# A change to a kernel

A Trainium2 kernel in raw Bass for eight cores. Each change is traced through the code before it is run; then its result is given, and at the end why.

## The inputs

From the reference program:

~~~python
D_MODEL = 1024
BATCH = 8
SEQ = 4096
DEPTH = 1
PLE_DIM = 256
D_FF = 2816
D_MIX = D_MODEL
CHUNK = 128
GM_HEADS = 4
GM_HEAD_DIM = 128
GM_WIDTH = GM_HEADS * GM_HEAD_DIM
SB_HEADS = 8
SB_HEAD_DIM = 64
SB_WIDTH = SB_HEADS * SB_HEAD_DIM
SB_BLOCK = 128
MIX_IN_WIDTH = 2 * GM_WIDTH + 3 * SB_WIDTH
EPS = 1e-6
kernel_name = "hybrid_gmlp_stickbreaking_macaron_block"
def setup_inputs(seed: int = 0) -> dict:
    key = jax.random.key(seed)
    ks = jax.random.split(key, 18)
    f32 = jnp.float32
    def nrm(k, shape, fan_in):
        return jax.random.normal(k, shape, f32) * (fan_in ** -0.5)
    def gain(k, shape):
        return jnp.ones(shape, f32) + 0.05 * jax.random.normal(k, shape, f32)
    return {
        "x": jax.random.normal(ks[0], (BATCH, SEQ, D_MODEL), f32),
        "p": jax.random.normal(ks[1], (DEPTH, BATCH, SEQ, PLE_DIM), f32),
        "ffn1_norm": gain(ks[2], (DEPTH, D_MODEL)),
        "ffn1_w_in": nrm(ks[3], (DEPTH, D_MODEL, 2 * D_FF), D_MODEL),
        "ffn1_w_out": nrm(ks[4], (DEPTH, D_FF, D_MODEL), D_FF),
        "mix_norm": gain(ks[5], (DEPTH, D_MODEL)),
        "w_mix_in": nrm(ks[6], (DEPTH, D_MODEL, MIX_IN_WIDTH), D_MODEL),
        "gmlp_v_norm": gain(ks[7], (DEPTH, GM_WIDTH)),
        "gmlp_w_s": nrm(ks[8], (DEPTH, GM_HEADS, CHUNK, CHUNK), CHUNK),
        "gmlp_b": jnp.ones((DEPTH, GM_HEADS, CHUNK), f32) + 0.1 * jax.random.normal(ks[9], (DEPTH, GM_HEADS, CHUNK), f32),
        "w_mix_out": nrm(ks[10], (DEPTH, D_MIX, D_MODEL), D_MIX),
        "ffn2_norm": gain(ks[11], (DEPTH, D_MODEL)),
        "ffn2_w_in": nrm(ks[12], (DEPTH, D_MODEL, 2 * D_FF), D_MODEL),
        "ffn2_w_out": nrm(ks[13], (DEPTH, D_FF, D_MODEL), D_FF),
        "ple_norm": gain(ks[14], (DEPTH, D_MODEL)),
        "ple_w_gate": nrm(ks[15], (DEPTH, D_MODEL, D_MODEL), D_MODEL),
        "ple_w_proj": nrm(ks[16], (DEPTH, PLE_DIM, D_MODEL), PLE_DIM),
        "final_norm": gain(ks[17], (D_MODEL,)),
    }
~~~

## The kernel

This version passes the check below. Parts that the changes do not touch are left out, as marked.

~~~python
import numpy as np
import concourse.bass as bass
import concourse.mybir as mybir
from concourse.bass_utils import run_bass_kernel_spmd
F32 = mybir.dt.float32
BF16 = mybir.dt.bfloat16
AF = mybir.ActivationFunctionType
ALU = mybir.AluOpType
D = 1024
DFF = 2816
NFF = DFF // 128
T = 512
EPS = 1e-6
RING = 12
NP = 4
NA = 3
NKV = 3
EARLY = 0.94
ENGS = ("pe", "act", "dve", "pool", "sp")
class Res:
    __slots__ = ("name", "w", "r")
    def __init__(self, name):
        self.name = name
        self.w = None
        self.r = {}
class Op:
    __slots__ = ("eng", "seq", "fn", "waits", "needed", "dma", "val")
class Sched:
    def __init__(self):
        self.q = {e: [] for e in ENGS}
        self.ncomp = {e: 0 for e in ENGS}
        self.obs = {e: {} for e in ENGS}
        self.dma_cnt = {}
    def op(self, eng, fn, reads=(), writes=(), dma=None, extra=()):
        o = Op()
        o.eng = eng
        o.fn = fn
        o.dma = dma
        o.needed = False
        o.val = 0
        waits = {}
        obs = self.obs[eng]
        def need(p):
            if p.dma is None:
                key = p.eng
                if p.eng == eng and eng == "pe" and dma is None:
                    return
            else:
                key = "dma:" + p.dma
            if obs.get(key, 0) >= p.seq:
                return
            cur = waits.get(key)
            if cur is None or cur.seq < p.seq:
                waits[key] = p
        for r in reads:
            if r.w is not None:
                need(r.w)
        for w in writes:
            if w.w is not None:
                need(w.w)
            for p in w.r.values():
                need(p)
        for p in extra:
            need(p)
        for key, p in waits.items():
            obs[key] = p.seq
            p.needed = True
        o.waits = list(waits.values())
        if dma is None:
            self.ncomp[eng] += 1
            o.seq = self.ncomp[eng]
            key = eng
        else:
            self.dma_cnt[dma] = self.dma_cnt.get(dma, 0) + 1
            o.seq = self.dma_cnt[dma]
            key = "dma:" + dma
        for r in reads:
            cur = r.r.get(key)
            if cur is None or cur.seq < o.seq:
                r.r[key] = o
        for w in writes:
            w.w = o
            w.r = {}
        self.q[eng].append(o)
        return o
    def emit(self, nc, block):
        sems = {e: nc.alloc_semaphore("s_" + e) for e in ENGS}
        dsems = {c: nc.alloc_semaphore("d_" + c) for c in self.dma_cnt}
# ... lines 89 to 94 left out
        def runner(ename):
            def f(eng):
                for o in self.q[ename]:
                    for p in o.waits:
                        if p.dma is None:
                            eng.wait_ge(sems[p.eng], p.val)
                        else:
                            eng.wait_ge(dsems[p.dma], 16 * p.seq)
                    ins = o.fn(eng)
                    if o.dma is not None:
# ... lines 105 to 113 left out
class Buf:
    __slots__ = ("ap", "res", "chan")
    def __init__(self, ap, res, chan=None):
        self.ap = ap
        self.res = res if isinstance(res, list) else [res]
        self.chan = chan
def f_mm(out, lhsT, rhs, start, stop, skip=False):
    if skip:
        return lambda e: e.matmul(out, lhsT, rhs, start=start, stop=stop, skip_group_check=True)
    return lambda e: e.matmul(out, lhsT, rhs, start=start, stop=stop)
def f_act(out, in_, func, bias=None, scale=None, accum_out=None):
    kw = {}
    if bias is not None:
        kw["bias"] = bias
    if scale is not None:
        kw["scale"] = scale
    if accum_out is not None:
        kw["accum_out"] = accum_out
    return lambda e: e.activation(out, in_, func, **kw)
def f_copy(out, in_):
    return lambda e: e.tensor_copy(out, in_)
def f_acopy(out, in_):
    return lambda e: e.activation(out, in_, AF.Copy)
def f_tt(out, in0, in1, op):
    return lambda e: e.tensor_tensor(out, in0, in1, op)
def f_ts(out, in0, s1, s2, op0, op1=None):
    if op1 is None:
        return lambda e: e.tensor_scalar(out, in0, s1, None, op0)
    return lambda e: e.tensor_scalar(out, in0, s1, s2, op0, op1)
def f_stt(out, in0, scalar, in1, op0, op1):
    return lambda e: e.scalar_tensor_tensor(out, in0, scalar, in1, op0, op1)
def f_scan(out, in0, in1, init, op0, op1):
    return lambda e: e.tensor_tensor_scan(out, in0, in1, init, op0, op1)
def f_dmat(out, in_):
    return lambda e: e.dma_start_transpose(out=out, in_=in_)
def f_memset(ap, v):
    return lambda e: e.memset(ap, v)
def f_dma(out, in_):
    return lambda e: e.dma_start(out=out, in_=in_)
def tile_unit_order():
# ... lines 154 to 168 left out
    for kp in range(4):
# ... lines 170 to 172 left out
    for kc in range(4):
        order.append(("mi_k", kc))
    for kp in range(4):
# ... lines 176 to 188 left out
def build(NT, interleave_on=True):
    nc = bass.Bass("TRN2", target_bir_lowering=False)
    S_TOK = NT * T
    def din(name, shape):
        return nc.dram_tensor(name, shape, F32, kind="ExternalInput").ap()
    order = tile_unit_order()
    NU = len(order)
    xT_d = din("xT", [D, S_TOK])
    pT_d = din("pT", [256, S_TOK])
# ... lines 198 to 203 left out
    outT_d = nc.dram_tensor("outT", [D, S_TOK], F32, kind="ExternalOutput").ap()
    uidx = {u: i for i, u in enumerate(order)}
    wscr = nc.dram_tensor("wscr", [NU, 128, 1024], BF16).ap()
    hscr = nc.dram_tensor("hscr", [NT, D, T], F32).ap()
    kvscr = nc.dram_tensor("kvscr", [NT, 128, 4096], BF16).ap()
    off = [(nc.sbuf_base + 63) // 64 * 64]
    top = nc.sbuf_top
    def salloc(name, shape, dtype, at=None):
        esz = 4 if dtype == F32 else 2
        n = 1
        for s in shape[1:]:
            n *= s
        nbytes = n * esz
        if at is None:
            o = off[0]
            off[0] += (nbytes + 63) // 64 * 64
            assert off[0] <= top, "SBUF overflow %d > %d" % (off[0], top)
        else:
            o = at
        return nc.alloc_sbuf_tensor_at(name, shape, dtype, offset=o), o
    scanm, _ = salloc("scanm", [128, 640], BF16)
    ones_bf, _ = salloc("ones_bf", [128, 128], BF16)
    ones_bf = ones_bf[:, :]
    g32, _ = salloc("g32", [128, 40], F32)
    gvg, _ = salloc("gvg", [128, 512], F32)
    bbc, _ = salloc("bbc", [128, 4, 128], F32)
    wsT, _ = salloc("wsT", [128, 4, 128], BF16)
    ssq, _ = salloc("ssq", [128, 4], F32)
    rs1, _ = salloc("rs1", [128, 4], F32)
    junk, _ = salloc("junk", [128, 4], F32)
    biasc, _ = salloc("biasc", [128, 4], F32)
    kvcur, _ = salloc("kvcur", [128, 4, 1024], BF16)
# ... lines 236 to 238 left out
    xnT, _ = salloc("xnT", [128, 8, T], BF16)
    gmo = [salloc("gmo%d" % i, [128, 4, T], BF16)[0] for i in range(2)]
    sbo, _ = salloc("sbo", [128, 4, T], BF16)
    pT, _ = salloc("pT", [128, 2, T], BF16)
    hid, scr_off = salloc("hid", [128, NFF, T], BF16)
    efb = [salloc("ef%d" % i, [128, T], F32)[0] for i in range(2)]
    upb = [salloc("up%d" % i, [128, T], F32)[0] for i in range(2)]
    sqb = [salloc("sq%d" % i, [128, T], BF16)[0] for i in range(8)]
    rrb = [salloc("rr%d" % i, [128, T], F32)[0] for i in range(2)]
    stp = [salloc("stp%d" % i, [128, T], F32)[0] for i in range(2)]
    ring = [salloc("ring%d" % i, [128, 1024], BF16)[0] for i in range(RING)]
    Pb = [salloc("P%d" % i, [128, 2, T + 1], F32)[0] for i in range(NP)]
    Ab = [salloc("A%d" % i, [128, 2, T], BF16)[0] for i in range(NA)]
    ATb = [salloc("AT%d" % i, [128, 8, T], BF16)[0] for i in range(2)]
    cst = salloc("cst", [128, 768], F32, at=scr_off)[0]
    wsm = salloc("wsm", [128, 4, 128], F32, at=scr_off + 4096)[0]
    scr_res = [Res("scr%d" % i) for i in range(NFF)]
    guT = salloc("guT", [128, 4, T], BF16, at=scr_off)[0]
    guT_res = [scr_res[i] for i in range(4)]
    gvn = salloc("gvn", [128, 4, T], BF16, at=scr_off + 4096)[0]
    gvn_res = [scr_res[4 + i] for i in range(4)]
    print("SBUF used %d of %d" % (off[0], top))
    zp = [nc.alloc_psum_tensor("zp%d" % i, [128, 1024], F32) for i in range(2)]
    hbank = [nc.alloc_psum_tensor("bank%d" % i, [128, 512], F32) for i in range(4, 8)]
    banks = [zp[0][:, 0:512], zp[0][:, 512:1024], zp[1][:, 0:512], zp[1][:, 512:1024]] + [b[:, :] for b in hbank]
    bank_res = [Res("bank%d" % i) for i in range(8)]
    R_const = Res("const")
    R_g = Res("g32")
    hT_resb = [[Res("hT%d_%d" % (i, k)) for k in range(8)] for i in range(3)]
    xnT_res = [Res("xnT%d" % k) for k in range(8)]
    gmo_res = [[Res("gmo%d_%d" % (i, k)) for k in range(4)] for i in range(2)]
    sbo_res = [Res("sbo%d" % k) for k in range(4)]
    qTb_res = [[Res("qT%d_%d" % (i, k)) for k in range(4)] for i in range(2)]
    kvcur_res = [Res("kvcur%d" % k) for k in range(4)]
    kvb_res = [Res("kvb%d" % k) for k in range(NKV)]
    kvscr_res = [Res("kvscr%d" % t) for t in range(NT)]
    hscr_res = [[Res("hscr%d_%d" % (t, g)) for g in range(4)] for t in range(NT)]
    P_res = [Res("P%d" % i) for i in range(NP)]
    A_res = [Res("A%d" % i) for i in range(NA)]
    AT_res = [[Res("AT%d_%d" % (i, b)) for b in range(4)] for i in range(2)]
    pT_res = [Res("pT%d" % k) for k in range(2)]
    ef_res = [Res("ef%d" % i) for i in range(2)]
    up_res = [Res("up%d" % i) for i in range(2)]
    sq_res = [Res("sq%d" % i) for i in range(8)]
    rr_res = [Res("rr%d" % i) for i in range(2)]
    stp_res = [Res("stp%d" % i) for i in range(2)]
    ring_res = [Res("ring%d" % i) for i in range(RING)]
    ssq_res = Res("ssq")
    rs1_res = Res("rs1")
    junk_res = Res("junk")
    misc_res = Res("misc")
    wscr_res = [Res("wscr%d" % i) for i in range(NU)]
    class DrySched:
        def op(self, *a, **k):
            return None
    class DryRing:
        def __init__(self):
            self.stream = []
        def get(self, u):
            self.stream.append(u)
            return Buf(ring[0], ring_res[0])
    counts = {}
    def program(S, rg, dry):
        class BankPool:
            def __init__(self, ids):
                self.ids = ids
                self.i = 0
            def next(self):
                b = self.ids[self.i % len(self.ids)]
                self.i += 1
                return Buf(banks[b], bank_res[b])
        allbanks = BankPool(list(range(8)))
        pools = {}
        pools["side"] = BankPool([5, 6, 7])
        def emit_copy(eng, out, in_, reads, writes):
            if eng == "act":
                S.op("act", f_acopy(out, in_), reads=reads, writes=writes)
            else:
                S.op(eng, f_copy(out, in_), reads=reads, writes=writes)
        S.op("sp", f_dma(cst[:, :], cst_d[:, :]), writes=scr_res[0:4], dma="c0")
        S.op("sp", f_dma(g32[:, :], norms_d[:, :]), writes=[R_g], dma="c1")
        S.op("sp", f_dma(gvg[:, :], gvn_d.partition_broadcast(128)), writes=[misc_res], dma="c2")
        S.op("sp", f_dma(bbc[:, :, :].rearrange("p h t -> p (h t)"), gb_d.partition_broadcast(128)), writes=[misc_res], dma="c3")
        S.op("sp", f_dma(wsm[:, :, :], gws_d[:, :, :]), writes=scr_res[4:6], dma="c4")
        S.op("dve", f_memset(ones_bf, 1.0), writes=[R_const])
        S.op("dve", f_memset(biasc[:, 0:1], 1024.0 * EPS), writes=[R_const])
        S.op("dve", f_memset(biasc[:, 1:2], 512.0 * EPS), writes=[R_const])
        S.op("dve", f_memset(biasc[:, 2:4], 1.0), writes=[R_const])
        S.op("dve", f_copy(scanm[:, :], cst[:, 128:768]), reads=scr_res[0:4], writes=[R_const])
        S.op("dve", f_ts(g32[:, :], g32[:, :], 32.0, None, ALU.mult), reads=[R_g], writes=[R_g])
        S.op("dve", f_ts(gvg[:, :], gvg[:, :], float(np.sqrt(512.0)), None, ALU.mult), reads=[misc_res], writes=[misc_res])
        for h in range(4):
            S.op("dve", f_tt(wsT[:, h, :], wsm[:, h, :], cst[:, 0:128], ALU.mult), reads=scr_res[0:6], writes=[misc_res])
        rr_i = [0]
        def square(hb, k):
            S.op("act", f_act(sqb[k][:, :], hTb[hb][:, k, :], AF.Square), reads=[hT_resb[hb][k]], writes=[sq_res[k]])
        def warm_ln():
            S.op("act", f_act(junk[:, 0:1], biasc[:, 2:3], AF.Ln), reads=[R_const], writes=[junk_res])
# ... lines 337 to 345 left out
        def norm_apply(ni, hb, k, r, out, out_res):
            S.op("dve", f_stt(out, hTb[hb][:, k, :], g32[:, ni * 8 + k:ni * 8 + k + 1], rrb[r][:, :], ALU.mult, ALU.mult),
                 reads=[hT_resb[hb][k], rr_res[r], R_g], writes=[out_res])
        def norm(ni, hb, bp, r=None):
            if r is None:
                r = norm_scale(bp)
            for k in range(8):
                norm_apply(ni, hb, k, r, xnT[:, k, :], xnT_res[k])
        def proj_group(us, src, src_res, bp):
            ws = [rg.get(u) for u in us]
            bks = [bp.next() for _ in us]
            for k in range(8):
                for w, bk in zip(ws, bks):
                    S.op("pe", f_mm(bk.ap, w.ap[:, k * 128:(k + 1) * 128], src[:, k, :], k == 0, k == 7),
                         reads=w.res + [src_res[k]], writes=bk.res)
            return bks
        pending = []
        def step_pending():
            if pending:
                try:
                    next(pending[0])
                except StopIteration:
                    pending.pop(0)
        def proj8(w, src, src_res, bank):
            for k in range(8):
                S.op("pe", f_mm(bank.ap, w.ap[:, k * 128:(k + 1) * 128], src[:, k, :], k == 0, k == 7),
                     reads=w.res + [src_res[k]], writes=bank.res)
        def ffn_gen(fi, ni, hb, bp, r=None):
            hT = hTb[hb]
            hT_res = hT_resb[hb]
            norm(ni, hb, bp, r)
            yield
            first = proj_group([("in", fi, 0, 0), ("in", fi, 0, 1), ("in", fi, 1, 0)], xnT, xnT_res, bp)
            yield
            for c in range(NFF):
                if c == 0:
                    bg, bu = first[0], first[1]
                else:
                    if c == 1:
                        bg = first[2]
                    else:
                        wg = rg.get(("in", fi, c, 0))
                        bg = bp.next()
                        proj8(wg, xnT, xnT_res, bg)
                        yield
                    wu = rg.get(("in", fi, c, 1))
                    bu = bp.next()
                    proj8(wu, xnT, xnT_res, bu)
                i = c % 2
                ef = efb[i][:, :]
                er = [ef_res[i]]
                S.op("act", f_act(ef, bg.ap, AF.Sigmoid), reads=bg.res, writes=er)
                S.op("dve", f_tt(ef, ef, bg.ap, ALU.mult), reads=er + bg.res, writes=er)
                S.op("act", f_acopy(upb[i][:, :], bu.ap), reads=bu.res, writes=[up_res[i]])
                S.op("pool", f_tt(hid[:, c, :], ef, upb[i][:, :], ALU.mult), reads=er + [up_res[i]], writes=[scr_res[c]])
                step_pending()
                yield
            while pending:
                step_pending()
            for j in range(8):
                by = bp.next()
                for piece in range(3):
                    w = rg.get(("out", fi, j, piece))
                    c0 = piece * 8
                    c1 = min(c0 + 8, NFF)
                    for c in range(c0, c1):
                        ci = c - c0
                        S.op("pe", f_mm(by.ap, w.ap[:, ci * 128:(ci + 1) * 128], hid[:, c, :], c == 0, c == NFF - 1),
                             reads=w.res + [scr_res[c]], writes=by.res)
                    if piece < 2:
                        yield
                S.op("dve", f_stt(hT[:, j, :], by.ap, 0.5, hT[:, j, :], ALU.mult, ALU.add), reads=by.res + [hT_res[j]], writes=[hT_res[j]])
                if j == 7:
                    warm_ln()
                square(hb, j)
                if j < 7:
                    yield
        def hbuf(t):
            return 0 if t == 0 else 1 if t % 2 else 2
        def load_x(ti):
            hb = hbuf(ti)
            for g in range(4):
                S.op("sp", f_dma(hTb[hb][:, 2 * g:2 * g + 2, :],
                                 xT_d[g * 256:(g + 1) * 256, ti * T:(ti + 1) * T].rearrange("(k p) t -> p k t", p=128)),
                     writes=[hT_resb[hb][2 * g], hT_resb[hb][2 * g + 1]], dma="x%d_%d" % (hb, g))
        def h_pieces(ti, g):
            return hscr[ti, g * 256:(g + 1) * 256, :].rearrange("(k p) t -> p k t", p=128)
        def spill_h(ti):
            hb = hbuf(ti)
            for g in range(4):
                S.op("sp", f_dma(h_pieces(ti, g), hTb[hb][:, 2 * g:2 * g + 2, :]),
                     reads=[hT_resb[hb][2 * g], hT_resb[hb][2 * g + 1]], writes=[hscr_res[ti][g]], dma="hs%d_%d" % (hb, g))
        def load_h(ti, hb):
            for g in range(4):
                S.op("sp", f_dma(hTb[hb][:, 2 * g:2 * g + 2, :], h_pieces(ti, g)), reads=[hscr_res[ti][g]],
                     writes=[hT_resb[hb][2 * g], hT_resb[hb][2 * g + 1]], dma="hl%d_%d" % (hb, g))
        def front_gen(ti, bp, r=None):
            for _ in ffn_gen(0, 0, hbuf(ti), bp, r):
                yield
            norm(1, hbuf(ti), bp)
            yield
        def run(gen):
            n = 0
            for _ in gen:
                n += 1
            return n
        def mix_front_gen(ti, nxt, bp):
            qT = qTb[ti % 2]
            qT_res = qTb_res[ti % 2]
            wv = []
            def u_proj(oc):
                w = rg.get(("mi_u", oc))
                bk = bp.next()
                proj8(w, xnT, xnT_res, bk)
                return lambda: S.op("act", f_act(guT[:, oc, :], bk.ap, AF.Gelu), reads=bk.res, writes=[guT_res[oc]])
            def gv_proj(tb):
                if tb == 0:
                    wv.extend(rg.get(("mi_gv", kp)) for kp in range(4))
# ... lines 464 to 468 left out
                def evac():
                    S.op("act", f_act(gvn[:, tb, :], bk.ap, AF.Gelu), reads=bk.res, writes=[gvn_res[tb]])
                    S.op("act", f_act(efb[tb % 2][:, :], gvn[:, tb, :], AF.Square, accum_out=ssq[:, tb:tb + 1]),
                         reads=[gvn_res[tb]], writes=[ef_res[tb % 2], ssq_res])
                return evac
            for grp in ((0, 1, 2), (3, 4, 5), (6, 7)):
                evacs = [u_proj(i) if i < 4 else gv_proj(i - 4) for i in grp]
                for ev in evacs:
                    ev()
                for _ in grp:
                    yield
            for qc in range(4):
                w = rg.get(("mi_q", qc))
                bk = bp.next()
                proj8(w, xnT, xnT_res, bk)
# ... lines 484 to 487 left out
            S.op("act", f_act(rs1[:, 0:4], ssq[:, 0:4], AF.Ln, bias=biasc[:, 1:2]), reads=[ssq_res, R_const], writes=[rs1_res])
            S.op("act", f_act(rs1[:, 0:4], rs1[:, 0:4], AF.Exp, scale=-0.5), reads=[rs1_res], writes=[rs1_res])
            pre_r.append(norm_scale(bp))
            for tb in range(4):
                S.op("dve", f_stt(gvn[:, tb, :], gvn[:, tb, :], rs1[:, tb:tb + 1], gvg[:, :], ALU.mult, ALU.mult),
                     reads=[gvn_res[tb], rs1_res, misc_res], writes=[gvn_res[tb]])
            yield
            for kc in range(4):
                w = rg.get(("mi_k", kc))
                bk = bp.next()
                proj8(w, xnT, xnT_res, bk)
                emit_copy("act", kvcur[:, kc, 0:512], bk.ap, bk.res, [kvcur_res[kc]])
                yield
            wv = [rg.get(("mi_v", kp)) for kp in range(4)]
            for tb in range(4):
                bk = bp.next()
                for k in range(8):
                    w = wv[k // 2]
                    S.op("pe", f_mm(bk.ap, xnT[:, k, tb * 128:(tb + 1) * 128], w.ap[:, (k % 2) * 512:(k % 2 + 1) * 512], k == 0, k == 7),
                         reads=w.res + [xnT_res[k]], writes=bk.res)
                emit_copy("act", kvcur[:, :, 512 + tb * 128:640 + tb * 128], bk.ap.rearrange("p (h d) -> p h d", h=4), bk.res, kvcur_res)
                yield
            if ti + 1 < NT:
                S.op("sp", f_dma(kvscr[ti, :, :], kvcur[:, :, :].rearrange("p h c -> p (h c)")), reads=kvcur_res, writes=[kvscr_res[ti]], dma="ks")
            for h in range(4):
                bk = bp.next()
                for tb in range(4):
                    S.op("pe", f_mm(bk.ap[:, tb * 128:(tb + 1) * 128], gvn[:, tb, h * 128:(h + 1) * 128], wsT[:, h, :], tb == 0, tb == 3),
                         reads=[gvn_res[tb], misc_res], writes=bk.res)
                ef = efb[h % 2]
                S.op("dve", f_tt(ef[:, :].rearrange("p (b t) -> p b t", b=4), bk.ap.rearrange("p (b t) -> p b t", b=4),
                                 bbc[:, h:h + 1, :].broadcast_to([128, 4, 128]), ALU.add),
                     reads=bk.res + [misc_res], writes=[ef_res[h % 2]])
                S.op("dve", f_tt(gmo[ti % 2][:, h, :], ef[:, :], guT[:, h, :], ALU.mult),
                     reads=[ef_res[h % 2], guT_res[h]], writes=[gmo_res[ti % 2][h]])
                yield
        def attention_gen(ti):
            qT = qTb[ti % 2]
            qT_res = qTb_res[ti % 2]
            items = [(hp, c) for hp in range(4) for c in range(ti, -1, -1)]
            NI = len(items)
            N = 4 * NI
            avb = Buf(banks[4], bank_res[4])
            kvs = {}
            kvn = [0]
            old = [m for m in range(NI) if items[m][1] < ti]
            def kv_load(q):
                if q >= len(old):
                    return
                m = old[q]
# ... lines 538 to 546 left out
            nextq = [NKV]
            def width(n):
                m, b = divmod(n, 4)
                return (b + 1) * 128 if items[m][1] == ti else T
            def carry(n):
# ... lines 552 to 555 left out
                else:
                    w0 = T - width(n - 4)
                    j = (n - 4) % NP
                    S.op("act", f_acopy(Pb[i][:, :, T:T + 1], Pb[j][:, :, w0:w0 + 1]), reads=[P_res[j]], writes=[P_res[i]])
            def s1(n):
                m, b = divmod(n, 4)
                hp, c = items[m]
                w0 = T - width(n)
                kv, kvr = kvs[m]
                z = zp[n % 2]
                zr = [bank_res[2 * (n % 2)], bank_res[2 * (n % 2) + 1]]
                for h in range(2):
                    S.op("pe", f_mm(z[:, h * T + w0:(h + 1) * T], qT[h * 64:(h + 1) * 64, hp, b * 128:(b + 1) * 128],
                                    kv[h * 64:(h + 1) * 64, 0:T - w0], True, True),
                         reads=kvr + [qT_res[hp]], writes=[zr[h]])
                zz = z[:, :].rearrange("p (h c) -> p h c", h=2)[:, :, w0:T]
                S.op("act", f_act(zz, zz, AF.Sigmoid, scale=-1.0), reads=zr, writes=zr)
            def s2(n):
                m, b = divmod(n, 4)
                w0 = T - width(n)
                z = zp[n % 2]
                i = n % NP
                P = Pb[i]
                for h in range(2):
                    if w0 + 128 <= T and items[m][1] == ti:
                        mk = scanm[:, 640 - (T - w0):640]
                    else:
                        mk = scanm[:, 0:T]
                    S.op("dve", f_scan(P[:, h, w0:T][:, ::-1], z[:, h * T + w0:(h + 1) * T][:, ::-1], mk[:, ::-1],
                                       P[:, h, T:T + 1], ALU.mult, ALU.max),
                         reads=[bank_res[2 * (n % 2) + h], P_res[i], R_const], writes=[P_res[i]])
                S.op("pool", f_tt(Ab[n % NA][:, :, 0:T - w0], P[:, :, w0 + 1:T + 1], P[:, :, w0:T], ALU.subtract),
                     reads=[P_res[i]], writes=[A_res[n % NA]])
            def s3(n):
                m, b = divmod(n, 4)
                w = width(n)
                A = Ab[n % NA]
                AT = ATb[m % 2]
                if w == T:
                    S.op("sp", f_dmat(AT[:, :, b * 128:(b + 1) * 128], A[:, :, :].rearrange("p h c -> p (h c)")),
                         reads=[A_res[n % NA]], writes=[AT_res[m % 2][b]], dma="t%d0" % (n % NA))
                else:
                    for h in range(2):
                        S.op("sp", f_dmat(AT[:, 4 * h:4 * h + b + 1, b * 128:(b + 1) * 128], A[:, h, 0:w]),
                             reads=[A_res[n % NA]], writes=[AT_res[m % 2][b]], dma="t%d%d" % (n % NA, h))
            def s4(m):
                hp, c = items[m]
                kv, kvr = kvs[m]
                AT = ATb[m % 2]
                for j in range(4):
                    t0 = j * 128 if c == ti else 0
                    for h in range(2):
                        S.op("pe", f_mm(avb.ap[h * 64:(h + 1) * 64, t0:T], kv[:, 512 + j * 128 + h * 64:512 + j * 128 + (h + 1) * 64],
                                        AT[:, 4 * h + j, t0:T], c == ti and j == 0, c == 0 and j == 3, skip=True),
                             reads=kvr + AT_res[m % 2], writes=avb.res)
                if c == 0:
                    S.op("dve", f_copy(sbo[:, hp, :], avb.ap), reads=avb.res, writes=[sbo_res[hp]])
                if c < ti:
                    kv_load(nextq[0])
                    nextq[0] += 1
            for n in range(N + 9):
# ... lines 617 to 625 left out
                if 0 <= n - 3 < N:
                    s3(n - 3)
                if n >= 8 and n % 4 == 0 and (n - 8) // 4 < NI:
                    s4((n - 8) // 4)
                yield
        def mix_out(ti):
            hb = hbuf(ti)
            hT = hTb[hb]
            hT_res = hT_resb[hb]
            for j in range(8):
                w = rg.get(("mo", j))
                bk = allbanks.next()
                for k in range(8):
                    src = gmo[ti % 2][:, k, :] if k < 4 else sbo[:, k - 4, :]
                    res = gmo_res[ti % 2][k] if k < 4 else sbo_res[k - 4]
                    S.op("pe", f_mm(bk.ap, w.ap[:, k * 128:(k + 1) * 128], src, k == 0, k == 7), reads=w.res + [res], writes=bk.res)
                S.op("dve", f_tt(hT[:, j, :], bk.ap, hT[:, j, :], ALU.add), reads=bk.res + [hT_res[j]], writes=[hT_res[j]])
            if ti + 1 < NT:
                spill_h(ti)
        def load_p(ti):
            for kk in range(2):
                S.op("sp", f_dma(stp[kk][:, :], pT_d[kk * 128:(kk + 1) * 128, ti * T:(ti + 1) * T]), writes=[stp_res[kk]], dma="p%d" % kk)
        def ple_gen(hb, bp, after):
            hT = hTb[hb]
            hT_res = hT_resb[hb]
            norm(3, hb, bp)
            yield
            first = proj_group([("pg", 0), ("pg", 1)], xnT, xnT_res, bp)
            yield
            for j in range(8):
                if j < 2:
                    bg = first[j]
                else:
                    wgt = rg.get(("pg", j))
                    bg = bp.next()
                    proj8(wgt, xnT, xnT_res, bg)
                    yield
                if j % 4 == 0:
                    w = rg.get(("pp", j // 4))
                bpj = bp.next()
                for kk in range(2):
                    c0 = kk * 512 + (j % 4) * 128
                    S.op("pe", f_mm(bpj.ap, w.ap[:, c0:c0 + 128], pT[:, kk, :], kk == 0, kk == 1), reads=w.res + [pT_res[kk]], writes=bpj.res)
                ef = efb[j % 2][:, :]
                er = [ef_res[j % 2]]
                S.op("act", f_act(ef, bg.ap, AF.Sigmoid), reads=bg.res, writes=er)
                S.op("dve", f_tt(ef, ef, bpj.ap, ALU.mult), reads=er + bpj.res, writes=er)
                S.op("pool", f_tt(hT[:, j, :], hT[:, j, :], ef, ALU.add), reads=er + [hT_res[j]], writes=[hT_res[j]])
                if after is not None and j < 4:
                    square(after, 2 * j)
                    square(after, 2 * j + 1)
                if after is not None and j == 5:
                    pre_r.append(norm_scale(bp))
                yield
        pre_r = []
        out_ops = []
        def final_gen(ti, hb, bp):
            for k in range(8):
                square(hb, k)
                if k % 2:
                    yield
            yield
            r = norm_scale(bp)
            yield
            for g in range(4):
                for k in (2 * g, 2 * g + 1):
                    norm_apply(4, hb, k, r, hTb[hb][:, k, :], hT_resb[hb][k])
                o = S.op("sp", f_dma(outT_d[g * 256:(g + 1) * 256, ti * T:(ti + 1) * T].rearrange("(k p) t -> p k t", p=128),
                                     hTb[hb][:, 2 * g:2 * g + 2, :]), reads=[hT_resb[hb][2 * g], hT_resb[hb][2 * g + 1]], dma="o%d" % g)
                out_ops.append(o)
                yield
        def back_gen(ti, hb, bp, after, r=None):
            load_p(ti)
            for _ in ffn_gen(1, 2, hb, bp, r):
                yield
            for kk in range(2):
                emit_copy("pool", pT[:, kk, :], stp[kk][:, :], [stp_res[kk]], [pT_res[kk]])
            for _ in ple_gen(hb, bp, after):
                yield
            pending.append(final_gen(ti, hb, bp))
        def interleave(key, ga, gb):
            if dry:
                na = run(ga)
                nb = run(gb)
                counts[key] = (na, nb)
                return
            na, nb = counts[key]
            done_b = 0
            for i, _ in enumerate(ga):
                target = int((i + 1) * nb * EARLY / na)
                while done_b < target:
                    next(gb)
                    done_b += 1
            for _ in gb:
                pass
        stages = []
        for ti in range(NT):
            st = []
            if ti + 1 < NT:
                if ti >= 2:
                    st.append(("B", ti - 2, 0))
                st.append(("F", ti + 1, hbuf(ti + 1)))
            else:
                st.append(("B", NT - 3, 0))
                st.append(("B", NT - 2, hbuf(NT - 2)))
            stages.append(st)
        side = pools["side"]
        def load_stage(stage):
            kind, t, hb = stage
            if kind == "F":
                load_x(t)
            else:
                load_h(t, hb)
        def dense_gen(ti):
            st = stages[ti]
            for i, (kind, t, hb) in enumerate(st):
                if kind == "F":
                    for _ in front_gen(t, side, pre_r.pop()):
                        yield
                else:
                    after = None
                    if i + 1 < len(st):
                        after = st[i + 1][2]
                        load_stage(st[i + 1])
                    for _ in back_gen(t, hb, side, after, pre_r.pop()):
                        yield
            if ti + 1 < NT:
                load_stage(stages[ti + 1][0])
                for _ in mix_front_gen(ti + 1, stages[ti + 1][0][2], side):
                    yield
            while pending:
                step_pending()
                yield
# ... lines 759 to 761 left out
        load_x(1)
        run(front_gen(0, allbanks))
        run(mix_front_gen(0, hbuf(1), allbanks))
        for ti in range(NT):
            interleave(("a", ti), attention_gen(ti), dense_gen(ti))
            mix_out(ti)
        last = hbuf(NT - 1)
        for k in range(8):
            square(last, k)
        run(back_gen(NT - 1, last, allbanks, None))
        while pending:
            step_pending()
        if not dry:
            S.op("sp", lambda e: e.nop(), extra=out_ops[-4:])
    dr = DryRing()
    program(DrySched(), dr, True)
    stream = dr.stream
    seen = set()
    first_occ = []
    for u in stream:
        first_occ.append(u not in seen)
        seen.add(u)
    S = Sched()
    class Ring:
        def __init__(self):
            self.consumed = 0
            self.loaded = 0
        def get(self, u):
            idx = self.consumed
            assert stream[idx] == u, (stream[idx], u)
            self.consumed += 1
            lim = min(idx + RING - 4, len(stream))
            while self.loaded < lim:
                L = self.loaded
                uu = stream[L]
                ui = uidx[uu]
                ncols = unit_cols(uu)
                sl = L % RING
                if first_occ[L]:
                    S.op("pool", f_dma(ring[sl][:, 0:ncols], wpk_d[ui, :, 0:ncols]), writes=[ring_res[sl]], dma="g%d" % sl)
                    if NT > 1:
                        S.op("sp", f_dma(wscr[ui, :, 0:ncols], ring[sl][:, 0:ncols]), reads=[ring_res[sl]], writes=[wscr_res[ui]], dma="w%d" % sl)
                else:
                    S.op("sp", f_dma(ring[sl][:, 0:ncols], wscr[ui, :, 0:ncols]), reads=[wscr_res[ui]], writes=[ring_res[sl]], dma="w%d" % sl)
                self.loaded += 1
            sl = idx % RING
            return Buf(ring[sl], ring_res[sl])
# ... lines 809 to 812 left out
_CACHE = {}
# ... lines 814 to 841 left out
def make_in_maps(inputs, NT, cores):
    f = lambda a: np.ascontiguousarray(np.asarray(a, dtype=np.float32))
    S_TOK = NT * T
# ... lines 845 to 875 left out
def kernel(**inputs):
    NT = 8
    if NT not in _CACHE:
# ... lines 879 to 881 left out
    res = run_bass_kernel_spmd(nc, in_maps, core_ids=list(range(8)))
# ... lines 883 to 885 left out
~~~

## The check

Each version is built for the chip and then run in the instruction-level simulator with its race detector on. The run must end, and the outputs must be finite and agree with the reference within bounds. A version can fail by a data race, a semaphore race, a deadlock, NaN or inf, wrong values, a read of memory that it has not written, or a refusal by the build. The simulator fills memory that was never written with NaN and refuses most reads of bytes that still belong to an earlier tile.

## Change 1, to the kernel above

~~~diff
--- before.py
+++ after.py
@@ -15,7 +15,7 @@
 NP = 4
 NA = 3
 NKV = 3
-EARLY = 0.94
+TAIL = 26.0
 ENGS = ("pe", "act", "dve", "pool", "sp")
 class Res:
     __slots__ = ("name", "w", "r")
@@ -221,7 +221,6 @@
         else:
             o = at
         return nc.alloc_sbuf_tensor_at(name, shape, dtype, offset=o), o
-    scanm, _ = salloc("scanm", [128, 640], BF16)
     ones_bf, _ = salloc("ones_bf", [128, 128], BF16)
     ones_bf = ones_bf[:, :]
     g32, _ = salloc("g32", [128, 40], F32)
@@ -245,7 +244,6 @@
     upb = [salloc("up%d" % i, [128, T], F32)[0] for i in range(2)]
     sqb = [salloc("sq%d" % i, [128, T], BF16)[0] for i in range(8)]
     rrb = [salloc("rr%d" % i, [128, T], F32)[0] for i in range(2)]
-    stp = [salloc("stp%d" % i, [128, T], F32)[0] for i in range(2)]
     ring = [salloc("ring%d" % i, [128, 1024], BF16)[0] for i in range(RING)]
     Pb = [salloc("P%d" % i, [128, 2, T + 1], F32)[0] for i in range(NP)]
     Ab = [salloc("A%d" % i, [128, 2, T], BF16)[0] for i in range(NA)]
@@ -258,9 +256,10 @@
     gvn = salloc("gvn", [128, 4, T], BF16, at=scr_off + 4096)[0]
     gvn_res = [scr_res[4 + i] for i in range(4)]
     print("SBUF used %d of %d" % (off[0], top))
-    zp = [nc.alloc_psum_tensor("zp%d" % i, [128, 1024], F32) for i in range(2)]
-    hbank = [nc.alloc_psum_tensor("bank%d" % i, [128, 512], F32) for i in range(4, 8)]
-    banks = [zp[0][:, 0:512], zp[0][:, 512:1024], zp[1][:, 0:512], zp[1][:, 512:1024]] + [b[:, :] for b in hbank]
+    zp = nc.alloc_psum_tensor("zp", [128, 1024], F32)
+    maskp = nc.alloc_psum_tensor("maskp", [128, 512], F32)
+    hbank = [nc.alloc_psum_tensor("bank%d" % i, [128, 512], F32) for i in range(3, 8)]
+    banks = [zp[:, 0:512], zp[:, 512:1024], None] + [b[:, :] for b in hbank]
     bank_res = [Res("bank%d" % i) for i in range(8)]
     R_const = Res("const")
     R_g = Res("g32")
@@ -281,7 +280,6 @@
     up_res = [Res("up%d" % i) for i in range(2)]
     sq_res = [Res("sq%d" % i) for i in range(8)]
     rr_res = [Res("rr%d" % i) for i in range(2)]
-    stp_res = [Res("stp%d" % i) for i in range(2)]
     ring_res = [Res("ring%d" % i) for i in range(RING)]
     ssq_res = Res("ssq")
     rs1_res = Res("rs1")
@@ -289,7 +287,10 @@
     misc_res = Res("misc")
     wscr_res = [Res("wscr%d" % i) for i in range(NU)]
     class DrySched:
-        def op(self, *a, **k):
+        def __init__(self):
+            self.cost = 0.0
+        def op(self, eng, *a, **k):
+            self.cost += {"pe": 0.216, "dve": 0.69}.get(eng, 0.0)
             return None
     class DryRing:
         def __init__(self):
@@ -307,9 +308,10 @@
                 b = self.ids[self.i % len(self.ids)]
                 self.i += 1
                 return Buf(banks[b], bank_res[b])
-        allbanks = BankPool(list(range(8)))
+        allbanks = BankPool([0, 1, 3, 4, 5, 6, 7])
         pools = {}
-        pools["side"] = BankPool([5, 6, 7])
+        pools["att"] = BankPool([0, 1, 3])
+        pools["side"] = BankPool([4, 5, 6, 7])
         def emit_copy(eng, out, in_, reads, writes):
             if eng == "act":
                 S.op("act", f_acopy(out, in_), reads=reads, writes=writes)
@@ -324,7 +326,7 @@
         S.op("dve", f_memset(biasc[:, 0:1], 1024.0 * EPS), writes=[R_const])
         S.op("dve", f_memset(biasc[:, 1:2], 512.0 * EPS), writes=[R_const])
         S.op("dve", f_memset(biasc[:, 2:4], 1.0), writes=[R_const])
-        S.op("dve", f_copy(scanm[:, :], cst[:, 128:768]), reads=scr_res[0:4], writes=[R_const])
+        S.op("dve", f_copy(maskp[:, :], cst[:, 256:768]), reads=scr_res[0:4], writes=[bank_res[2]])
         S.op("dve", f_ts(g32[:, :], g32[:, :], 32.0, None, ALU.mult), reads=[R_g], writes=[R_g])
         S.op("dve", f_ts(gvg[:, :], gvg[:, :], float(np.sqrt(512.0)), None, ALU.mult), reads=[misc_res], writes=[misc_res])
         for h in range(4):
@@ -360,6 +362,15 @@
                          reads=w.res + [src_res[k]], writes=bk.res)
             return bks
         pending = []
+        deferred = []
+        hold = [False]
+        def defer(fn, n):
+            deferred.append([n, fn])
+        def tick(flush=False):
+            for d in deferred:
+                d[0] -= 1
+            while deferred and (flush or deferred[0][0] <= 0):
+                deferred.pop(0)[1]()
         def step_pending():
             if pending:
                 try:
@@ -430,9 +441,8 @@
                      writes=[hT_resb[hb][2 * g], hT_resb[hb][2 * g + 1]], dma="x%d_%d" % (hb, g))
         def h_pieces(ti, g):
             return hscr[ti, g * 256:(g + 1) * 256, :].rearrange("(k p) t -> p k t", p=128)
-        def spill_h(ti):
-            hb = hbuf(ti)
-            for g in range(4):
+        def spill_h(ti, g):
+                hb = hbuf(ti)
                 S.op("sp", f_dma(h_pieces(ti, g), hTb[hb][:, 2 * g:2 * g + 2, :]),
                      reads=[hT_resb[hb][2 * g], hT_resb[hb][2 * g + 1]], writes=[hscr_res[ti][g]], dma="hs%d_%d" % (hb, g))
         def load_h(ti, hb):
@@ -449,6 +459,7 @@
             for _ in gen:
                 n += 1
             return n
+        kv_free = [True]
         def mix_front_gen(ti, nxt, bp):
             qT = qTb[ti % 2]
             qT_res = qTb_res[ti % 2]
@@ -472,6 +483,7 @@
                          reads=[gvn_res[tb]], writes=[ef_res[tb % 2], ssq_res])
                 return evac
             for grp in ((0, 1, 2), (3, 4, 5), (6, 7)):
+                hold[0] = grp[0] < 6
                 evacs = [u_proj(i) if i < 4 else gv_proj(i - 4) for i in grp]
                 for ev in evacs:
                     ev()
@@ -492,23 +504,6 @@
                 S.op("dve", f_stt(gvn[:, tb, :], gvn[:, tb, :], rs1[:, tb:tb + 1], gvg[:, :], ALU.mult, ALU.mult),
                      reads=[gvn_res[tb], rs1_res, misc_res], writes=[gvn_res[tb]])
             yield
-            for kc in range(4):
-                w = rg.get(("mi_k", kc))
-                bk = bp.next()
-                proj8(w, xnT, xnT_res, bk)
-                emit_copy("act", kvcur[:, kc, 0:512], bk.ap, bk.res, [kvcur_res[kc]])
-                yield
-            wv = [rg.get(("mi_v", kp)) for kp in range(4)]
-            for tb in range(4):
-                bk = bp.next()
-                for k in range(8):
-                    w = wv[k // 2]
-                    S.op("pe", f_mm(bk.ap, xnT[:, k, tb * 128:(tb + 1) * 128], w.ap[:, (k % 2) * 512:(k % 2 + 1) * 512], k == 0, k == 7),
-                         reads=w.res + [xnT_res[k]], writes=bk.res)
-                emit_copy("act", kvcur[:, :, 512 + tb * 128:640 + tb * 128], bk.ap.rearrange("p (h d) -> p h d", h=4), bk.res, kvcur_res)
-                yield
-            if ti + 1 < NT:
-                S.op("sp", f_dma(kvscr[ti, :, :], kvcur[:, :, :].rearrange("p h c -> p (h c)")), reads=kvcur_res, writes=[kvscr_res[ti]], dma="ks")
             for h in range(4):
                 bk = bp.next()
                 for tb in range(4):
@@ -521,13 +516,35 @@
                 S.op("dve", f_tt(gmo[ti % 2][:, h, :], ef[:, :], guT[:, h, :], ALU.mult),
                      reads=[ef_res[h % 2], guT_res[h]], writes=[gmo_res[ti % 2][h]])
                 yield
+            while not kv_free[0]:
+                yield
+            for kc in range(4):
+                w = rg.get(("mi_k", kc))
+                bk = bp.next()
+                proj8(w, xnT, xnT_res, bk)
+                emit_copy("act", kvcur[:, kc, 0:512], bk.ap, bk.res, [kvcur_res[kc]])
+                yield
+            hold[0] = True
+            wv = [rg.get(("mi_v", kp)) for kp in range(4)]
+            for tb in range(4):
+                bk = bp.next()
+                for k in range(8):
+                    w = wv[k // 2]
+                    S.op("pe", f_mm(bk.ap, xnT[:, k, tb * 128:(tb + 1) * 128], w.ap[:, (k % 2) * 512:(k % 2 + 1) * 512], k == 0, k == 7),
+                         reads=w.res + [xnT_res[k]], writes=bk.res)
+                emit_copy("act", kvcur[:, :, 512 + tb * 128:640 + tb * 128], bk.ap.rearrange("p (h d) -> p h d", h=4), bk.res, kvcur_res)
+                hold[0] = tb < 3
+                yield
+            if ti + 1 < NT:
+                S.op("sp", f_dma(kvscr[ti, :, :], kvcur[:, :, :].rearrange("p h c -> p (h c)")), reads=kvcur_res, writes=[kvscr_res[ti]], dma="ks")
         def attention_gen(ti):
+            kv_free[0] = False
             qT = qTb[ti % 2]
             qT_res = qTb_res[ti % 2]
             items = [(hp, c) for hp in range(4) for c in range(ti, -1, -1)]
             NI = len(items)
             N = 4 * NI
-            avb = Buf(banks[4], bank_res[4])
+            avb = Buf(banks[3], bank_res[3])
             kvs = {}
             kvn = [0]
             old = [m for m in range(NI) if items[m][1] < ti]
@@ -562,28 +579,24 @@
                 hp, c = items[m]
                 w0 = T - width(n)
                 kv, kvr = kvs[m]
-                z = zp[n % 2]
-                zr = [bank_res[2 * (n % 2)], bank_res[2 * (n % 2) + 1]]
+                zr = [bank_res[0], bank_res[1]]
+                i = n % NP
                 for h in range(2):
-                    S.op("pe", f_mm(z[:, h * T + w0:(h + 1) * T], qT[h * 64:(h + 1) * 64, hp, b * 128:(b + 1) * 128],
+                    S.op("pe", f_mm(zp[:, h * T + w0:(h + 1) * T], qT[h * 64:(h + 1) * 64, hp, b * 128:(b + 1) * 128],
                                     kv[h * 64:(h + 1) * 64, 0:T - w0], True, True),
                          reads=kvr + [qT_res[hp]], writes=[zr[h]])
-                zz = z[:, :].rearrange("p (h c) -> p h c", h=2)[:, :, w0:T]
-                S.op("act", f_act(zz, zz, AF.Sigmoid, scale=-1.0), reads=zr, writes=zr)
+                S.op("act", f_act(Pb[i][:, :, w0:T], zp[:, :].rearrange("p (h c) -> p h c", h=2)[:, :, w0:T], AF.Sigmoid, scale=-1.0),
+                     reads=zr, writes=[P_res[i]])
             def s2(n):
                 m, b = divmod(n, 4)
                 w0 = T - width(n)
-                z = zp[n % 2]
                 i = n % NP
                 P = Pb[i]
+                mk = maskp[:, w0:T][:, ::-1] if items[m][1] == ti else maskp[:, 0:1].broadcast_to([128, T])
                 for h in range(2):
-                    if w0 + 128 <= T and items[m][1] == ti:
-                        mk = scanm[:, 640 - (T - w0):640]
-                    else:
-                        mk = scanm[:, 0:T]
-                    S.op("dve", f_scan(P[:, h, w0:T][:, ::-1], z[:, h * T + w0:(h + 1) * T][:, ::-1], mk[:, ::-1],
+                    S.op("dve", f_scan(P[:, h, w0:T][:, ::-1], P[:, h, w0:T][:, ::-1], mk,
                                        P[:, h, T:T + 1], ALU.mult, ALU.max),
-                         reads=[bank_res[2 * (n % 2) + h], P_res[i], R_const], writes=[P_res[i]])
+                         reads=[P_res[i], bank_res[2]], writes=[P_res[i]])
                 S.op("pool", f_tt(Ab[n % NA][:, :, 0:T - w0], P[:, :, w0 + 1:T + 1], P[:, :, w0:T], ALU.subtract),
                      reads=[P_res[i]], writes=[A_res[n % NA]])
             def s3(n):
@@ -600,6 +613,8 @@
                              reads=[A_res[n % NA]], writes=[AT_res[m % 2][b]], dma="t%d%d" % (n % NA, h))
             def s4(m):
                 hp, c = items[m]
+                if hp == 3 and c == ti:
+                    kv_free[0] = True
                 kv, kvr = kvs[m]
                 AT = ATb[m % 2]
                 for j in range(4):
@@ -627,29 +642,29 @@
                     s3(n - 3)
                 if n >= 8 and n % 4 == 0 and (n - 8) // 4 < NI:
                     s4((n - 8) // 4)
-                yield
+                yield 0.2 + (width(n) / T if n < N else 1.0)
         def mix_out(ti):
             hb = hbuf(ti)
             hT = hTb[hb]
             hT_res = hT_resb[hb]
             for j in range(8):
                 w = rg.get(("mo", j))
-                bk = allbanks.next()
+                bk = pools["att"].next()
                 for k in range(8):
                     src = gmo[ti % 2][:, k, :] if k < 4 else sbo[:, k - 4, :]
                     res = gmo_res[ti % 2][k] if k < 4 else sbo_res[k - 4]
                     S.op("pe", f_mm(bk.ap, w.ap[:, k * 128:(k + 1) * 128], src, k == 0, k == 7), reads=w.res + [res], writes=bk.res)
                 S.op("dve", f_tt(hT[:, j, :], bk.ap, hT[:, j, :], ALU.add), reads=bk.res + [hT_res[j]], writes=[hT_res[j]])
-            if ti + 1 < NT:
-                spill_h(ti)
+                if ti + 1 < NT and j % 2:
+                    defer(lambda g=j // 2: spill_h(ti, g), 5)
         def load_p(ti):
-            for kk in range(2):
-                S.op("sp", f_dma(stp[kk][:, :], pT_d[kk * 128:(kk + 1) * 128, ti * T:(ti + 1) * T]), writes=[stp_res[kk]], dma="p%d" % kk)
+            S.op("pool", f_dma(pT[:, :, :], pT_d[:, ti * T:(ti + 1) * T].rearrange("(k p) t -> p k t", p=128)), writes=pT_res, dma="p")
         def ple_gen(hb, bp, after):
             hT = hTb[hb]
             hT_res = hT_resb[hb]
             norm(3, hb, bp)
             yield
+            hold[0] = True
             first = proj_group([("pg", 0), ("pg", 1)], xnT, xnT_res, bp)
             yield
             for j in range(8):
@@ -676,6 +691,7 @@
                     square(after, 2 * j + 1)
                 if after is not None and j == 5:
                     pre_r.append(norm_scale(bp))
+                hold[0] = j < 7
                 yield
         pre_r = []
         out_ops = []
@@ -690,34 +706,46 @@
             for g in range(4):
                 for k in (2 * g, 2 * g + 1):
                     norm_apply(4, hb, k, r, hTb[hb][:, k, :], hT_resb[hb][k])
+                defer(lambda g=g: store_out(ti, hb, g), 3)
+                yield
+        def store_out(ti, hb, g):
                 o = S.op("sp", f_dma(outT_d[g * 256:(g + 1) * 256, ti * T:(ti + 1) * T].rearrange("(k p) t -> p k t", p=128),
                                      hTb[hb][:, 2 * g:2 * g + 2, :]), reads=[hT_resb[hb][2 * g], hT_resb[hb][2 * g + 1]], dma="o%d" % g)
                 out_ops.append(o)
-                yield
         def back_gen(ti, hb, bp, after, r=None):
             load_p(ti)
             for _ in ffn_gen(1, 2, hb, bp, r):
                 yield
-            for kk in range(2):
-                emit_copy("pool", pT[:, kk, :], stp[kk][:, :], [stp_res[kk]], [pT_res[kk]])
             for _ in ple_gen(hb, bp, after):
                 yield
             pending.append(final_gen(ti, hb, bp))
-        def interleave(key, ga, gb):
+        def interleave(key, ga, gb, mid):
             if dry:
-                na = run(ga)
-                nb = run(gb)
-                counts[key] = (na, nb)
+                wa = list(ga)
+                c0 = S.cost
+                wb = []
+                for _ in gb:
+                    wb.append(S.cost - c0)
+                mid()
+                counts[key] = (sum(wa), wb)
                 return
-            na, nb = counts[key]
-            done_b = 0
-            for i, _ in enumerate(ga):
-                target = int((i + 1) * nb * EARLY / na)
-                while done_b < target:
+            ta, wb = counts[key]
+            early = max(0.5, 1.0 - TAIL / wb[-1])
+            na = 0.0
+            nb = 0
+            for w in ga:
+                na += w
+                while nb < len(wb) and wb[nb] < na / ta * wb[-1] * early:
                     next(gb)
-                    done_b += 1
-            for _ in gb:
-                pass
+                    tick()
+                    nb += 1
+            for q, _ in enumerate(gb):
+                tick()
+                if mid is not None and q >= 4 and not hold[0]:
+                    mid()
+                    mid = None
+            if mid is not None:
+                mid()
         stages = []
         for ti in range(NT):
             st = []
@@ -732,6 +760,7 @@
         side = pools["side"]
         def load_stage(stage):
             kind, t, hb = stage
+            tick(True)
             if kind == "F":
                 load_x(t)
             else:
@@ -763,18 +792,20 @@
         run(front_gen(0, allbanks))
         run(mix_front_gen(0, hbuf(1), allbanks))
         for ti in range(NT):
-            interleave(("a", ti), attention_gen(ti), dense_gen(ti))
-            mix_out(ti)
+            interleave(("a", ti), attention_gen(ti), dense_gen(ti), lambda: mix_out(ti))
+        tick(True)
         last = hbuf(NT - 1)
         for k in range(8):
             square(last, k)
         run(back_gen(NT - 1, last, allbanks, None))
         while pending:
             step_pending()
+        tick(True)
         if not dry:
             S.op("sp", lambda e: e.nop(), extra=out_ops[-4:])
+    program(DrySched(), DryRing(), True)
     dr = DryRing()
-    program(DrySched(), dr, True)
+    program(DrySched(), dr, False)
     stream = dr.stream
     seen = set()
     first_occ = []
~~~

### Trace

1. Inventory, in diff order.
- `EARLY` becomes `TAIL`. `scanm`, `stp` and `stp_res` go.
- PSUM becomes `zp` (banks 0-1), `maskp` (bank 2) and `hbank` (banks 3-7), with `banks[2]` None.
- `DrySched` gains a cost. Pools become all = 0,1,3-7; att = 0,1,3; side = 4-7.
- The mask copy goes to `maskp`. `deferred`, `hold` and `tick` are new; `spill_h` is per group.
- In `mix_front_gen`, K/V moves after the gmlp loop, behind `kv_free`. `avb` takes bank 3.
- `s1` writes the sigmoid into `Pb`. `s2` scans P in place with a PSUM mask. `s4` sets `kv_free`. The attention yields carry weights.
- `mix_out` uses the att pool and defers spills. `load_p` is a casting Pool DMA. Output stores are deferred.
- `interleave` takes `mid`, `load_stage` flushes, and there are two dry passes.

2. PSUM space: `zp` is 4 KiB (2 banks), `maskp` 1 bank, five `hbank` tensors 5 banks, total 8. Does anything reach `banks[2]`? Each printed pool omits 2, and `avb` uses 3, so no printed user gets None. SBUF only shrinks.

3. Mask values. Old diagonal: `scanm[:, 640-W:640]`, which is `cst[:, 768-W:768]`. New: `maskp[:, w0:T]`, which is `cst[:, 256+w0:768]`, and with w0 = 512-W this is the same range. For b=0, w0=384 gives cst 640..767 both ways; for b=3, w0=0 gives 256..767. Off the diagonal the old mask was scanm 0..511 and the new one repeats cst column 256, which is scanm column 128. These agree if the off-diagonal mask is constant. `_consts` is left out, but a mask that masks nothing off the diagonal fits a constant.

4. Operand rules for the scan: in0 is P in SBUF and in1 is `maskp` in PSUM, so there is one PSUM tensor input, the most the Trainium skill's PSUM page allows VectorE. The output is SBUF fp32. In place, each element is read and written at the same position, and the initial column T lies outside w0:T. The mask write is fp32 into PSUM by VectorE, which is legal. It registers bank_res[2], which every scan reads.

5. `s1` with one `zp`. For n=0, matmuls write banks 0 and 1, then ACT reads both and writes P0. For n=1, the matmuls have `writes=[zr[h]]`, whose reader is that ACT op, so PE waits. No bank conflict arises.

6. P slots: NP=4, so P[n%4] is rewritten by `s1(n)`. Its old readers are scan(n-4) and the Pool subtract(n-4). Are these emitted before `s1(n)`? `s3(n-3)` runs at trip n and needs s2(n-3) emitted by then, so s2(n-4) is from trip n-1 or earlier. The ACT write then waits on Pool through P_res[i].

7. Carry: `j = (n-4) % NP` equals i, so `carry(n)` copies P[i] column w0 to column T of the same buffer. Now `s1(n)` overwrites w0:T of it. The carry must be emitted before `s1(n)`; if after, it would pick up a sigmoid and give wrong values. The loop lines 617 to 625 that place the call are left out. Nothing printed shows the wrong order, so this stays the open risk. With carry first, the sigmoid's WAW wait on P_res[i] orders the two, and column T survives.

8. kvcur: K/V of tile ti+1 overwrite the kvcur that diagonal items use. The last diagonal item is (3, ti). `if hp == 3 and c == ti: kv_free[0] = True` stands at the top of `s4`, but `s4` does not yield, so its matmuls are recorded before the side generator resumes. Its s1 calls came at earlier trips. `attention_gen` sets False on its first step, ahead of any `next(gb)`. In the first dry pass attention is exhausted first, so the spin loop does not hang there. In the real pass spins only add yields, so `nb < len(wb)` cannot run off the end. Before tile 0 it is True.

9. The kvscr store now follows the last V yield. The trailing `for q, _ in enumerate(gb)` exhausts the generator, so the store is recorded before the next attention's loads.

10. Ring hazard: at `get(idx)`, loads go up to idx+7, and slot (idx+7)%12 last held unit idx-5. So unit idx-5 must already be fully used. `mid` makes 8 gets in a row; does any generator hold weights at that point?
- gv: `hold` is True through group (3,4,5), which fetches four gv weights. It becomes False as group (6,7) starts, whose matmuls are emitted before its yields.
- V: `hold` is True before the four gets, and False only after tb=3.
- PLE: `pp` is held over j=0..3 and 4..7; `hold` is True until j=7.
- FFN: `proj_group`, `proj8` and each out piece use their weights before yielding.
So no held slot is overtaken. The FFN `by` bank, open across yields, is in 4-7, while mix_out uses 0,1,3.

11. Does the stream match? The second dry pass runs with `dry=False` on the same `counts`, and `hold` and `kv_free` are rebuilt per program, so order is deterministic. `out_ops` of None is harmless to DrySched.

12. mix_out(ti) inside dense_gen(ti): it reads gmo[ti%2] while the front writes gmo[(ti+1)%2]. It reads sbo, complete since `ga` ended. It writes hbuf(ti). For ti=0 that is 0, with side buffers 1 and 2. For ti=3 it is 1, with side buffers 0 and 2. For ti=7 it is 1, with side 0 and 2. No overlap.

13. Deferred spills: can x(ti+2) or load_h be recorded before the spill? Buffer 1 after tile 1 is reloaded with x(3) in dense_gen(2) through `load_stage`, whose `tick(True)` flushes first. load_h(0,0) in dense_gen(1) likewise follows spill(0). For tile 6, spill(6) precedes load_h(6,2) in dense_gen(7). `lambda g=...` binds g, and ti is a parameter.

14. Deferred stores: buffer 0 is reloaded only through `load_stage`, so stores go first. Tile 6 is flushed before the tail, tile 7 by the last `tick(True)`, ahead of `out_ops[-4:]`. Channels o0-o3 gain no intermediate wait.

15. load_p: fp32 to bf16 on GpSimd; the skill's DMA page gives cast during DMA to that queue. Shape [128,2,512] matches on both sides. It waits on earlier PE readers through `pT_res`, and the next "p" DMA waits on the previous one through the same resource, so one semaphore never has two in flight. The removed Pool copies' waits are replaced by PE waiting on "p".

16. Deadlock: every wait names an operation recorded earlier, and queues keep recording order, so no cycle forms.

17. Side pool of four: at most three banks are open at once (`first`), so slack grows.

18. Weighing: no printed line gives a fault. The riskiest new access is the sigmoid into P[n%4], closed for scan and subtract by P_res[i], with the carry order unseen. The `mid` insertion is closed by `hold` for the ring slots and by the disjoint banks (0,1,3 against 4-7) for PSUM. The forecast is a pass, with wrong values the likeliest alternative.

Verdict before the run: it passes the check (chance of passing: 82 in 100).

### Result

The version passed the check. It also gave the right result on a Trainium2 chip.

## Why change 1 passed

A near version failed with a data race:

~~~text
PsumBankConflict: PSUM bank conflict (core 0): Activation READ(bank7) and the earlier DVE READ(bank7) both use PSUM bank 7, partitions 0-31, and nothing orders them: the earlier instruction is DVE instruction #2141 and engine Activation is only synchronized with DVE instructions through #2136.
Prior Instruction I-28385 : DVE TensorTensor out=[dt.float32@hT1_59_set+2048:[[4096, 128], [1, 512]]] in=[dt.float32@bank7_set:[[512, 128], [1, 512]], dt.float32@hT1_59_set+2048:[[4096, 128], [1, 512]]] op=AluOpType.add  update:S[s_dve]++1
[cut]
~~~

From that version to this one (the hunks that bear on the fault; 8 others are left out):

~~~diff
--- before.py
+++ after.py
@@ -311,4 +311,5 @@
         allbanks = BankPool([0, 1, 3, 4, 5, 6, 7])
         pools = {}
+        pools["att"] = BankPool([0, 1, 3])
         pools["side"] = BankPool([4, 5, 6, 7])
         def emit_copy(eng, out, in_, reads, writes):
@@ -639,5 +650,5 @@
             for j in range(8):
                 w = rg.get(("mo", j))
-                bk = allbanks.next()
+                bk = pools["att"].next()
                 for k in range(8):
                     src = gmo[ti % 2][:, k, :] if k < 4 else sbo[:, k - 4, :]
@@ -729,5 +742,5 @@
             for q, _ in enumerate(gb):
                 tick()
-                if q == 4:
+                if mid is not None and q >= 4 and not hold[0]:
                     mid()
                     mid = None
~~~

`mix_out` used to run after `interleave` had drained the side generator. Now `mid()` records it between two of that generator's yields, where banks may be written but not yet read: `first`, or `bg` after `proj8(...)` and a `yield`.

`Res` tracks only what is already recorded. If `mix_out` took such a bank, its matmuls would overwrite it with no wait for the future reader, and its DVE add would read it. The resumed ACT read would then wait only for the last PE writer, not for that DVE read.

The near version drew from `allbanks.next()`, which includes bank 7. Its message shows this pattern: the DVE add of `bank7` into `hT1`, then `Activation READ(bank7)`, synchronized only through #2136 against #2141. The ACT instruction is not printed; likely it is a Sigmoid of a held gate bank. The held projection would also have been overwritten.

The lines that prevent it at any yield are `pools["att"] = BankPool([0, 1, 3])` and `bk = pools["att"].next()`, disjoint from side 4-7; `not hold[0]` also keeps `mid()` out while the PLE's `first` or `bg` is held. Attention has finished with 0, 1 and 3 when `mid()` can run. The rule that two engines, reads included, may not meet in one bank and quadrant comes from the message and the Trainium skill's PSUM page. `not hold[0]` also keeps the eight `mo` gets away from held ring weights; no run shown isolates it.

The trace in hindsight. Step 10 decided it: "is in 4-7, while mix_out uses 0,1,3". It names only `by`, whose printed reader is DVE. The near version's ACT reader points rather to a bank such as `first` or `bg`, which the same split covers. The last step ranked the sigmoid into P[n%4] as riskiest, not this bank insertion. 

Steps 3, 6 and 7 rested on left-out lines: the constants and the order of `carry`, `s1` and `s2`. The pass settles in the simulator that the off-diagonal mask and the carry order give right values; the separate chip run also gave the right result.

To carry over. When a block is moved to run between the yields of a generator, list the PSUM banks and ring slots that generator holds at each yield, and check that the block draws from disjoint banks and cannot overtake a held slot. Recorded dependencies do not protect a reader that has not yet been recorded.
